# A change to a kernel

A Trainium2 kernel in Tile for eight cores. Each change is traced through the code before it is run; then its result is given, and at the end why.

## The inputs

From the reference program:

~~~python
D_MODEL = 2048
BATCH = 1
SEQ = 256
DEPTH = 2
N_A = DEPTH // 2
N_B = DEPTH - N_A
A_HEADS = 16
Q_LORA = 512
KV_LORA = 512
NOPE_DIM = 128
ROPE_DIM = 64
V_DIM = 128
ROPE_THETA = 10000.0
B_HEADS = 16
B_HEAD_DIM = 128
D_FF = 4 * D_MODEL
Q_BLOCK = 128
NORM_EPS = 1e-6
kernel_name = "yoco_mla_stickbreaking_trunk"
_drawn_inputs = setup_float32
def setup_float32(seed: int = 0) -> dict:
    key = jax.random.key(0)
    ks = jax.random.split(key, 24)
    f32 = jnp.float32
    def w(k, shape, fan_in):
        return jax.random.normal(k, shape, f32) * (fan_in ** -0.5)
    def gain(k, shape):
        return 1.0 + 0.05 * jax.random.normal(k, shape, f32)
    return {
        "x": jax.random.normal(ks[0], (BATCH, SEQ, D_MODEL), f32),
        "a_pre_g": gain(ks[1], (N_A, D_MODEL)),
        "a_post_g": gain(ks[2], (N_A, D_MODEL)),
        "a_w_dq_dkv": w(ks[3], (N_A, D_MODEL, Q_LORA + KV_LORA + ROPE_DIM), D_MODEL),
        "a_q_norm_g": gain(ks[4], (N_A, Q_LORA)),
        "a_kv_norm_g": gain(ks[5], (N_A, KV_LORA)),
        "a_w_uq": w(ks[6], (N_A, Q_LORA, A_HEADS * (NOPE_DIM + ROPE_DIM)), Q_LORA),
        "a_w_ukv": w(ks[7], (N_A, KV_LORA, A_HEADS * (NOPE_DIM + V_DIM)), KV_LORA),
        "a_w_o": w(ks[8], (N_A, A_HEADS * V_DIM, D_MODEL), A_HEADS * V_DIM),
        "kv_norm_g": gain(ks[9], (D_MODEL,)),
        "w_kv_shared": w(ks[10], (D_MODEL, 2 * B_HEADS * B_HEAD_DIM), D_MODEL),
        "b_pre_g": gain(ks[11], (N_B, D_MODEL)),
        "b_post_g": gain(ks[12], (N_B, D_MODEL)),
        "b_w_q": w(ks[13], (N_B, D_MODEL, B_HEADS * B_HEAD_DIM), D_MODEL),
        "b_w_o": w(ks[14], (N_B, B_HEADS * B_HEAD_DIM, D_MODEL), B_HEADS * B_HEAD_DIM),
        "mlp_pre_g": gain(ks[15], (DEPTH, D_MODEL)),
        "mlp_post_g": gain(ks[16], (DEPTH, D_MODEL)),
        "mlp_w_up": w(ks[17], (DEPTH, D_MODEL, D_FF), D_MODEL),
        "mlp_w_down": w(ks[18], (DEPTH, D_FF, D_MODEL), D_FF),
    }
def setup_float32(seed=0):
    import zlib
    import numpy as np
    out = dict(_drawn_inputs(seed))
    spreads = {}
    factors = {'b_pre_g': 6.251}
    for name, (base, spread) in spreads.items():
        noise = np.random.default_rng([zlib.crc32(name.encode()), seed]).standard_normal(out[name].shape)
        drawn = base * np.exp(spread * noise) if base else spread * noise
        out[name] = __import__('jax').numpy.asarray(drawn.astype(out[name].dtype))
    for name, factor in factors.items():
        out[name] = (out[name] * factor).astype(out[name].dtype)
    return out
def setup_inputs():
    return {k: jnp.asarray(v).astype(jnp.bfloat16) for k, v in setup_float32(0).items()}
~~~

## The kernel

This version passes the check below.

~~~python
import numpy as np
import ml_dtypes
import concourse.bass as bass
import concourse.tile as tile
from concourse import mybir
BF = mybir.dt.bfloat16
F32 = mybir.dt.float32
ACT = mybir.ActivationFunctionType
ALU = mybir.AluOpType
AX = mybir.AxisListType
ALL8 = ("core_a", "core_b", "hbm")
EPS = 1e-6
D = 2048
NC_ = 16
NEG = -1.0e30
def input_shard_spec():
    return {
        "a_w_uq": (None, None, ALL8),
        "a_w_ukv": (None, None, ALL8),
        "a_w_o": (None, ALL8, None),
        "b_w_q": (None, None, ALL8),
        "b_w_o": (None, ALL8, None),
        "mlp_w_up": (None, None, ALL8),
        "mlp_w_down": (None, ALL8, None),
    }
def _tables():
    p = np.arange(128)
    ident = np.eye(128, dtype=np.float32)
    ones = np.ones((128, 128), np.float32)
    causal_kq = np.where(p[:, None] > p[None, :], NEG, 0.0)
    causal_qk = np.where(p[None, :] > p[:, None], NEG, 0.0)
    strict_kq = np.where(p[:, None] >= p[None, :], NEG, 0.0)
    sel = (p[:, None] % 16 == np.arange(16)[None, :]).astype(np.float32)
    own = (p[:, None] // 8 == np.arange(16)[None, :]).astype(np.float32)
    tb = np.concatenate([ident, ones, causal_kq, causal_qk, strict_kq, sel, own], axis=1).astype(ml_dtypes.bfloat16)
    pos = np.arange(256, dtype=np.float32)
    inv = (10000.0 ** (-np.arange(0, 64, 2, dtype=np.float32) / 64)).astype(np.float32)
    ang = (pos[:, None] * inv[None, :]).astype(np.float32)
    c, s = np.cos(ang).T, np.sin(ang).T
    cos = np.concatenate([c, c, c, c], axis=0)
    sin = np.concatenate([-s, s, -s, s], axis=0)
    suffix = np.where(p[:, None] > p[None, :], -1.0, 0.0)
    return tb, np.concatenate([cos, sin, suffix], axis=1).astype(np.float32)
class _Pinned:
    def __init__(self, tc, eng):
        self.tc, self.eng, self.last, self.on = tc, eng, None, False
    def __getattr__(self, name):
        f = getattr(self.eng, name)
        def call(*a, **k):
            i = f(*a, **k)
            if self.on and self.last is not None:
                self.tc.add_manual_dep(i.ins, self.last.ins.name,
                                       mybir.DependencyInfo(mybir.DependencyClass.NoSync, mybir.DependencyReason.DATA),
                                       reason="issue order")
            if hasattr(i, "ins"):
                self.last = i
            return i
        return call
def kernel(tc, ins, outs):
    nc = tc.nc
    ins = {k: v[:] for k, v in ins.items()}
    out = outs[0][0]
    V, A, T, P, SY = _Pinned(tc, nc.vector), _Pinned(tc, nc.scalar), nc.tensor, nc.gpsimd, nc.sync
    def pinned(fn, *a):
        V.on = A.on = True
        r = fn(*a)
        V.on = A.on = False
        return r
    tb_np, tf_np = _tables()
    tb_d = nc.inline_tensor(tb_np, name="tbl_b")
    tf_d = nc.inline_tensor(tf_np, name="tbl_f")
    pid = SY.partition_id()
    import contextlib
    es = contextlib.ExitStack()
    with es:
        cst = es.enter_context(tc.sbuf_pool(name="cst", bufs=1))
        wk = es.enter_context(tc.sbuf_pool(name="wk", bufs=2))
        wp = es.enter_context(tc.sbuf_pool(name="wp", bufs=8))
        ea_es = contextlib.ExitStack()
        ea = ea_es.enter_context(tc.sbuf_pool(name="ea", bufs=1))
        pb = es.enter_context(tc.psum_pool(name="pb", bufs=6))
        py = es.enter_context(tc.psum_pool(name="py", bufs=1))
        def ps(dt=F32, cols=512):
            return pb.tile([128, cols], dt, tag="big", name="psb")
        def w_(shape, dt, tag, bufs=None):
            return wk.tile(shape, dt, tag=tag, name=tag, **({"bufs": bufs} if bufs else {}))
        A.preload_act_table_set("natural_log_exp_and_others")
        recent = []
        win = [3]
        def ld(dst, src):
            i = SY.dma_start(out=dst, in_=src)
            window = win[0]
            if len(recent) >= window:
                tc.add_manual_dep(i.ins, recent[-window].ins.name,
                                  mybir.DependencyInfo(mybir.DependencyClass.Sync, mybir.DependencyReason.DATA),
                                  reason="load window")
            recent.append(i)
        def ldw(dst, src, n):
            m = dst.shape[1] // n
            for i in range(n):
                ld(dst[:, m * i:m * i + m], src[:, m * i:m * i + m])
        rows = lambda ap: ap.rearrange("(c p) -> c p", p=128)
        kpf = lambda ap: ap.rearrange("(c p) f -> p c f", p=128)
        x2 = ins["x"][0]
        dq = ins["a_w_dq_dkv"][0]
        tb = cst.tile([128, tb_np.shape[1]], BF, name="tb")
        ident, ones, m_kq, m_qk, m_st, sel, own = (
            tb[:, 0:128], tb[:, 128:256], tb[:, 256:384], tb[:, 384:512], tb[:, 512:640], tb[:, 640:656], tb[:, 656:672])
        g0r = ea.tile([24, 128], BF, name="g0r")
        g1r = ea.tile([128, 128], BF, name="g1r")
        A.dma_start(out=tb[:], in_=tb_d[:, :])
        A.dma_start(out=g0r[0:16, :], in_=rows(ins["a_pre_g"].flatten()))
        tf = cst.tile([128, 640], F32, name="tf")
        cosT, sinT, sufF = tf[:, 0:256], tf[:, 256:512], tf[:, 512:640]
        cf = cst.tile([128, 3, 128], F32, name="cf")
        nonesF, onesF, identF = cf[:, 0, :], cf[:, 1, :], cf[:, 2, :]
        jk = ea.tile([128, 128], BF, name="jk")
        P.memset(jk[:], 0.25)
        P.memset(nonesF, -1.0)
        P.memset(onesF, 1.0)
        xt = [ea.tile([128, D], BF, name=f"x{h}") for h in range(2)]
        wdq = ea.tile([128, 16, 128], BF, name="wdq")
        for k in range(2):
            ld(xt[0][:, 1024 * k:1024 * k + 1024], x2[0:128, 1024 * k:1024 * k + 1024])
        dqc = kpf(dq[:, bass.ds(pid * 128, 128)])
        ldw(wdq[:], dqc, 2)
        wuq = ea.tile([128, 4, 384], BF, name="wuq")
        ld(wuq[:], kpf(ins["a_w_uq"][0]))
        wkr = ea.tile([128, 16, 64], BF, name="wkr")
        ldw(wkr[:], kpf(dq[:, 1024:1088]), 2)
        ld(tf[:, 0:512], tf_d[:, 0:512])
        wukv = ea.tile([128, 4, 2, 256], BF, name="wukv")
        ldw(wukv[:].rearrange("p c h f -> p c (h f)"), kpf(ins["a_w_ukv"][0]), 2)
        for k in range(2):
            ld(xt[1][:, 1024 * k:1024 * k + 1024], x2[128:256, 1024 * k:1024 * k + 1024])
        A.dma_start(out=g0r[16:20, :], in_=rows(ins["a_q_norm_g"].flatten()))
        A.dma_start(out=g0r[20:24, :], in_=rows(ins["a_kv_norm_g"].flatten()))
        P.dma_start(out=g1r[0:16, :], in_=rows(ins["a_post_g"].flatten()))
        P.dma_start(out=g1r[16:48, :], in_=rows(ins["mlp_pre_g"].flatten()))
        P.dma_start(out=g1r[48:80, :], in_=rows(ins["mlp_post_g"].flatten()))
        P.dma_start(out=g1r[80:96, :], in_=rows(ins["kv_norm_g"].flatten()))
        P.dma_start(out=g1r[96:112, :], in_=rows(ins["b_pre_g"].flatten()))
        P.dma_start(out=g1r[112:128, :], in_=rows(ins["b_post_g"].flatten()))
        xo = ea.tile([32, D], BF, name="xo")
        for h in range(2):
            ld(xo[16 * h:16 * h + 16, :], x2[bass.ds(pid * 16 + 128 * h, 16), :])
        wo = [None, None]
        def load_wo(i, pool):
            wo[i] = pool.tile([128, 2, D], BF, name=f"wo{i}")
            src = (ins["a_w_o"] if i == 0 else ins["b_w_o"])[0]
            for j in range(2):
                for k in range(2):
                    ld(wo[i][:, k, 1024 * j:1024 * j + 1024], src[128 * k:128 * k + 128, 1024 * j:1024 * j + 1024])
        load_wo(0, ea)
        ld(sufF, tf_d[:, 512:640])
        up, dn = [[], []], [[], []]
        def load_mlp(l, extra=(), mid=None):
            extra = list(extra)
            for i in range(4):
                t = extra.pop(0) if extra else wp.tile([128, 4096], BF, tag="mw", name=f"up{l}{i}")
                tv = t[:].rearrange("p (c f) -> p c f", c=16)
                ldw(tv, kpf(ins["mlp_w_up"][l][:, 256 * i:256 * i + 256]), 4)
                up[l].append(tv)
            if mid:
                mid()
            for i in range(4):
                t = extra.pop(0) if extra else wp.tile([128, 4096], BF, tag="mw", name=f"dn{l}{i}")
                dn[l].append(t[:].rearrange("p (k f) -> p k f", k=2))
            for j in range(2):
                for i in range(4):
                    src = ins["mlp_w_down"][l][256 * i:256 * i + 256, :].rearrange("(k p) f -> p k f", p=128)
                    for k in range(2):
                        ld(dn[l][i][:, k, 1024 * j:1024 * j + 1024], src[:, k, 1024 * j:1024 * j + 1024])
        load_mlp(0, mid=lambda: win.__setitem__(0, 4))
        lat = [cst.tile([128, 8, 128], BF, name=f"lat{h}") for h in range(2)]
        rsb = [[cst.tile([128, 1024], BF, name=f"rs{h}{j}") for j in range(2)] for h in range(2)]
        agb = [cst.tile([128, 8, 256], BF, name=f"ag{h}") for h in range(2)]
        sgb = [cst.tile([128, 8, 16], F32, name=f"sg{h}") for h in range(2)]
        fin = agb
        hres = [cst.tile([128, 16, 16], F32, name=f"h{h}") for h in range(2)]
        hgn = [cst.tile([128, 16, 16], F32, name=f"hg{h}") for h in range(2)]
        epsc = cst.tile([128, 1], F32, name="epsc")
        V.memset(epsc[:], EPS)
        kr = cst.tile([128, 2, 256], BF, name="kr")
        V.memset(kr[:], 0.0)
        g = cst.tile([128, 152], F32, name="g")
        gg = cst.tile([128, 4, 16], F32, name="gg")
        xT = [ea.tile([128, 16, 128], BF, name=f"xT{h}") for h in range(2)]
        evx = [ea.tile([128, 128], F32, name=f"evx{h}") for h in range(2)]
        rx = [ea.tile([128, 128], F32, name=f"rx{h}") for h in range(2)]
        wqr = ea.tile([128, 4, 2, 64], BF, name="wqr")
        wqx = ea.tile([128, 4, 2, 64], BF, name="wqx")
        qT = cst.tile([128, 2, 256], BF, name="qT")
        qr = cst.tile([128, 256], BF, name="qr")
        kT = cst.tile([128, 2, 256], BF, name="kT")
        vt = [cst.tile([128, 2, 128], BF, name=f"v{h}") for h in range(2)]
        oT = [cst.tile([128, 2, 128], BF, name=f"oT{h}") for h in range(2)]
        ev2 = [cst.tile([128, 16], F32, name=f"ev2{h}") for h in range(2)]
        hid = [cst.tile([128, 8, 128], BF, name=f"hid{h}") for h in range(2)]
        shared = [t[:] for t in lat + rsb[0] + rsb[1] + agb + sgb]
        cc = es.enter_context(tc.collective(replica_groups=[list(range(8))], shared_outs=shared, sems=34))
        slot = iter(cc.sems)
        def send(dst, src, **pat):
            s = next(slot)
            inc = cc.remote_dma_broadcast_einops(dst, src, remote_sem=s, **pat)
            cc.wait_inc(s, inc, acquire=[dst])
        es.enter_context(tc.manual_schedule(engines={mybir.EngineType.PE}))
        gv = lambda i: g[:, 16 * i:16 * i + 16]
        g_apost, g_mpre, g_mpost, g_kvn, g_bpre, g_bpost, g_apre = (
            gv(0), [gv(1), gv(2)], [gv(3), gv(4)], gv(5), gv(6), gv(7), gv(8))
        g_q, g_kv = g[:, 144:148], g[:, 148:152]
        def bct(ap, n=16):
            return ap.unsqueeze(2).to_broadcast([128, ap.shape[1], n])
        def b1(ap, n=2):
            return ap.unsqueeze(1).to_broadcast([128, n, ap.shape[1]])
        def rstd(dst, src, scale, shape, bias=None):
            ln = w_(shape, F32, "ln")
            A.activation(ln[:], src, ACT.Ln, scale=scale, bias=bias[:] if bias is not None else 0.0)
            A.activation(dst, ln[:], ACT.Exp, scale=-0.5)
        ab = lambda ap, a=2: ap.rearrange("p (a b) -> p a b", a=a)
        fl = lambda ap: ap.rearrange("p a b -> p (a b)")
        def e_(shape, dt, tag):
            return ea.tile(shape, dt, tag=tag, name=tag)
        def spin(n):
            pj = py.tile([128, 16, 16], F32, tag="y", name="pyt")
            for _ in range(n):
                T.matmul(pj[:, 0:8, :].rearrange("p a b -> p (a b)"), lhsT=jk[:], rhs=jk[:], start=True, stop=True)
        def gains0():
            pg = ps(BF, 32)
            T.transpose(pg[:, 0:24], g0r[:], ident[0:24, 0:24])
            V.tensor_copy(g[:, 128:144], pg[:, 0:16])
            V.tensor_copy(g[:, 144:152], pg[:, 16:24])
        def gains1():
            pg = ps(BF, 128)
            T.transpose(pg[:], g1r[:], ident)
            V.tensor_copy(g[:, 0:128], pg[:])
            V.tensor_tensor(gg[:, 0, :], g_apost, g_mpre[0], ALU.mult)
            V.tensor_tensor(gg[:, 1, :], g_bpost, g_mpre[1], ALU.mult)
        def x_tr(h):
            for b in range(4):
                p_ = ps(BF, 512)
                for i in range(4):
                    T.transpose(p_[:, 128 * i:128 * i + 128], xt[h][:, 128 * (4 * b + i):128 * (4 * b + i) + 128], ident)
                if b == 3 or h == 0:
                    V.tensor_tensor(xT[h][:, 4 * b:4 * b + 4, :], ab(p_[:], 4), bct(g_apre[:, 4 * b:4 * b + 4], 128), ALU.mult)
                else:
                    for i in range(4):
                        A.activation(xT[h][:, 4 * b + i, :], p_[:, 128 * i:128 * i + 128], ACT.Copy,
                                     scale=g_apre[:, 4 * b + i:4 * b + i + 1])
        lsi = [None, None]
        def latent(h):
            pl = ps()
            for c in range(16):
                T.matmul(pl[:, 0:128], lhsT=wdq[:, c, :], rhs=xT[h][:, c, :], start=c == 0, stop=c == 15)
            ls = w_([128, 128], BF, "ls")
            lsi[h] = V.tensor_copy(ls[:], pl[:, 0:128])
            send(lat[h][:], ls[:], repeat="R p f -> S p R f")
        vxs = [None, None]
        def vx_sq(h):
            vx = w_([128, 2], F32, "vx")
            vxs[h] = vx
            o = agb[h][:].rearrange("p r f -> p (r f)")
            for k in range(2):
                cs = slice(1024 * k, 1024 * k + 1024)
                A.activation(o[:, cs], xt[h][:, cs], ACT.Square, accum_out=vx[:, k:k + 1])
                yield
        def vx_fin(h):
            vx = w_([128, 1], F32, "vxm")
            V.tensor_tensor(vx[:], vxs[h][:, 0:1], vxs[h][:, 1:2], ALU.add)
            V.tensor_scalar(vx[:], vx[:], 1.0 / D, EPS, ALU.mult, ALU.add)
            dg = e_([128, 128], F32, "dg")
            V.tensor_scalar(dg[:], identF, vx[:], None, ALU.mult)
            pv = ps()
            T.matmul(pv[:, 0:128], lhsT=onesF, rhs=dg[:], start=True, stop=True)
            V.tensor_scalar(evx[h][:], pv[:, 0:128], EPS, None, ALU.mult)
            rstd(rx[h][:], pv[:, 0:128], 1.0, [128, 128])
        def krope(h):
            tk = slice(128 * h, 128 * h + 128)
            pk = ps()
            for c in range(16):
                T.matmul(pk[0:64, 0:128], lhsT=wkr[:, c, :], rhs=xT[h][:, c, :], start=c == 0, stop=c == 15)
            yield
            kw = e_([64, 2, 128], F32, "kw")
            V.last, V.on = lgi[h], True
            V.tensor_tensor(kw[:, 0, :], pk[0:64, 0:128], rx[h][0:64, :], ALU.mult)
            V.on = False
            V.tensor_copy(kw[0:32, 1, :], kw[32:64, 0, :])
            V.tensor_copy(kw[32:64, 1, :], kw[0:32, 0, :])
            V.tensor_tensor(kw[:, 0, :], kw[:, 0, :], cosT[0:64, tk], ALU.mult)
            V.tensor_tensor(kw[:, 1, :], kw[:, 1, :], sinT[0:64, tk], ALU.mult)
            V.tensor_tensor(kr[0:64, 0, tk], kw[:, 0, :], kw[:, 1, :], ALU.add)
            V.tensor_copy(kr[64:128, 1, tk], kr[0:64, 0, tk])
            yield
        def prep_uq():
            V.last, V.on = lsi[0], True
            w4 = wuq[:].rearrange("p c (h f) -> p c h f", h=2)
            V.tensor_copy(wqr[:], w4[:, :, :, 128:192])
            V.on = False
            V.tensor_copy(wqx[:, :, :, 0:32], w4[:, :, :, 160:192])
            V.tensor_copy(wqx[:, :, :, 32:64], w4[:, :, :, 128:160])
        def prep_xo():
            po = ps(BF, 512)
            for c in range(16):
                T.transpose(po[:, 32 * c:32 * c + 32], xo[:, 128 * c:128 * c + 128], ident[0:32, 0:32])
            pv = po[:].rearrange("p (c h t) -> p c h t", c=16, h=2)
            for h in range(2):
                V.tensor_copy(hres[h][:], pv[:, :, h, :])
                V.tensor_tensor(hgn[h][:], hres[h][:], bct(g_mpre[0]), ALU.mult)
        lgi = [None, None]
        def qkv_a(h):
            tk = slice(128 * h, 128 * h + 128)
            lg = e_([128, 8, 128], BF, f"lg{h}")
            V.on = A.on = h == 1
            lgi[h] = V.tensor_tensor(lg[:, 0:4, :], lat[h][:, 0:4, :], bct(g_q, 128), ALU.mult)
            sq = e_([128, 8, 128], BF, f"sql{h}")
            A.activation(sq[:], lat[h][:], ACT.Square)
            V.on = A.on = False
            P.tensor_tensor(lg[:, 4:8, :], lat[h][:, 4:8, :], bct(g_kv, 128), ALU.mult)
            pq = ps()
            for j in range(2):
                for c in range(4):
                    T.matmul(pq[:, 128 * j:128 * j + 128], lhsT=wuq[:, c, 192 * j:192 * j + 128], rhs=lg[:, c, :], start=c == 0, stop=c == 3)
            pst = ps()
            for j in range(2):
                for c in range(4):
                    T.matmul(pst[:, 128 * j:128 * j + 128], lhsT=ones, rhs=sq[:, 4 * j + c, :], start=c == 0, stop=c == 3)
            for j, w in enumerate((wqr, wqx)):
                for c in range(4):
                    T.matmul(pq[:, 256 + 128 * j:384 + 128 * j], lhsT=fl(w[:, c, :, :]), rhs=lg[:, c, :], start=c == 0, stop=c == 3)
            ms = e_([128, 2, 128], F32, "ms")
            V.scalar_tensor_tensor(ms[:], ab(pst[:, 0:256]), 1.0 / 512, b1(evx[h][:]), ALU.mult, ALU.add)
            s = e_([128, 2, 128], F32, f"s2{h}")
            ln = e_([128, 2, 128], F32, "lns")
            A.activation(ln[:], ms[:], ACT.Ln)
            A.activation(s[:], ln[:], ACT.Exp, scale=-0.5)
            yield
            pk = ps()
            for j in range(2):
                for c in range(4):
                    T.matmul(pk[:, 128 * j:128 * j + 128], lhsT=wukv[:, c, j, 0:128], rhs=lg[:, 4 + c, :], start=c == 0, stop=c == 3)
            cs = e_([128, 2, 128], F32, "csq")
            P.tensor_tensor(cs[:, 0, :], cosT[:, tk], s[:, 0, :], ALU.mult)
            P.tensor_tensor(cs[:, 1, :], sinT[:, tk], s[:, 0, :], ALU.mult)
            V.on = h == 1
            V.tensor_tensor(qT[:, :, tk], ab(pq[:, 0:256]), s[:, 0:1, :].to_broadcast([128, 2, 128]), ALU.mult)
            V.on = False
            V.tensor_tensor(cs[:], cs[:], ab(pq[:, 256:512]), ALU.mult)
            V.tensor_tensor(qr[:, tk], cs[:, 0, :], cs[:, 1, :], ALU.add)
            V.tensor_tensor(kT[:, :, tk], ab(pk[:, 0:256]), s[:, 1:2, :].to_broadcast([128, 2, 128]), ALU.mult)
            pv = ps()
            for c in range(4):
                T.matmul(pv[:, 0:256], lhsT=lg[:, 4 + c, :], rhs=wukv[:, c, :, 128:256], start=c == 0, stop=c == 3)
            pc = py.tile([128, 16], F32, tag="st", name="pst")
            T.matmul(pc[:, 0:1], lhsT=s[0:1, 1, :], rhs=onesF[0:1, 0:1], start=True, stop=True)
            yield
            col = w_([128, 1], F32, "col")
            A.activation(col[:], pc[:, 0:1], ACT.Copy)
            A.activation(fl(vt[h][:]), pv[:, 0:256], ACT.Copy, scale=col[:])
        def attn_a(h):
            tk = slice(128 * h, 128 * h + 128)
            nk = h + 1
            pS, pT = ps(), ps()
            for j in range(2):
                o = pS[:, 256 * j:256 * j + 128 * nk]
                T.matmul(o, lhsT=qT[:, j, tk], rhs=kT[:, j, 0:128 * nk], start=True, stop=False)
                T.matmul(o, lhsT=qr[:, tk], rhs=kr[:, j, 0:128 * nk], start=False, stop=False)
                T.matmul(pS[:, 256 * j + 128 * h:256 * j + 128 * h + 128], lhsT=ident, rhs=m_qk, start=False, stop=True)
            nm = w_([128, 2], F32, "nm")
            V.tensor_reduce(nm[:], ab(pS[:])[:, :, 0:128 * nk], AX.X, ALU.max, negate=True)
            dm = w_([128, 2, 128], BF, "dm")
            for j in range(2):
                V.tensor_scalar(dm[:, j, :], ident, nm[:, j:j + 1], None, ALU.mult)
            yield
            for kb in range(nk):
                ks = slice(128 * kb, 128 * kb + 128)
                for j in range(2):
                    o = pT[:, 256 * kb + 128 * j:256 * kb + 128 * j + 128]
                    T.matmul(o, lhsT=kT[:, j, ks], rhs=qT[:, j, tk], start=True, stop=False)
                    T.matmul(o, lhsT=kr[:, j, ks], rhs=qr[:, tk], start=False, stop=False)
                    if kb == h:
                        T.matmul(o, lhsT=ident, rhs=m_kq, start=False, stop=False)
                    T.matmul(o, lhsT=ones, rhs=dm[:, j, :], start=False, stop=True)
            pt = w_([128, 512], BF, "pt")
            A.activation(pt[:, 0:256 * nk], pT[:, 0:256 * nk], ACT.Exp, scale=192.0 ** -0.5)
            yield
            po = ps()
            for kb in range(nk):
                T.matmul(po[:, 256:512], lhsT=ones, rhs=pt[:, 256 * kb:256 * kb + 256], start=kb == 0, stop=kb == nk - 1)
            for j in range(2):
                for kb in range(nk):
                    T.matmul(po[:, 128 * j:128 * j + 128], lhsT=vt[kb][:, j, :],
                             rhs=pt[:, 256 * kb + 128 * j:256 * kb + 128 * j + 128], start=kb == 0, stop=kb == nk - 1)
            rs = w_([128, 256], F32, "rsum", 1)
            ln = w_([128, 256], F32, "lsum", 1)
            A.activation(ln[:], po[:, 256:512], ACT.Ln)
            A.activation(rs[:], ln[:], ACT.Exp, scale=-1.0)
            V.tensor_tensor(fl(oT[h][:]), po[:, 0:256], rs[:], ALU.mult)
        def evac_send(h, prods):
            for j in range(2):
                sb = w_([128, 1024], BF, "send", 4)
                pp = [ps(), ps()]
                yield from prods[j](pp)
                A.activation(sb[:, 0:512], pp[0][:], ACT.Copy)
                V.tensor_copy(sb[:, 512:1024], pp[1][:])
                send(rsb[h][j][:], sb[:], rearrange="R (S t) f -> S (R t) f", sizes={"t": 16})
                yield
        def evac_send4(h, prods):
            for j in range(2):
                sb = w_([128, 1024], BF, "send", 4)
                pp = [ps(), ps()]
                gen = prods[j](pp, True)
                for gi in range(2):
                    o = 512 * gi
                    for _ in range(2):
                        next(gen, None)
                    A.activation(sb[:, o:o + 512], pp[gi][:], ACT.Copy)
                    send(rsb[h][j][:, o:o + 512], sb[:, o:o + 512], rearrange="R (S t) f -> S (R t) f", sizes={"t": 16})
                    yield
        def wo_(i, h):
            def mk(pi):
                def mm(pp):
                    for gi in range(2):
                        c0 = 1024 * pi + 512 * gi
                        for j in range(2):
                            T.matmul(pp[gi][:], lhsT=oT[h][:, j, :], rhs=wo[i][:, j, c0:c0 + 512], start=j == 0, stop=j == 1)
                    return iter(())
                return mm
            return evac_send(h, [mk(pi) for pi in range(2)])
        def stat_mm(sq):
            pst = py.tile([128, 16], F32, tag="st", name="pst")
            for c in range(16):
                T.matmul(pst[:], lhsT=ones, rhs=sq[:, c, :], start=c == 0, stop=c == 15)
            return pst
        def post(h, gcrit, gpost, gnext2, mlp, mode):
            pyt = py.tile([128, 16, 16], F32, tag="y", name="pyt")
            sq = w_([128, 16, 16], BF, "sq")
            t1 = w_([128, 16, 16], F32, "t1")
            pst = py.tile([128, 16], F32, tag="st", name="pst")
            def part_sum(j):
                for c in range(8 * j, 8 * j + 8):
                    T.matmul(pst[:], lhsT=ones, rhs=sq[:, c, :], start=c == 0, stop=c == 15)
            for j in range(2):
                cs = slice(8 * j, 8 * j + 8)
                for c in range(8 * j, 8 * j + 8):
                    T.matmul(pyt[:, c, :], lhsT=rsb[h][j][:, 128 * (c % 8):128 * (c % 8) + 128], rhs=sel, start=True, stop=True)
                if j == 1:
                    part_sum(0)
                A.activation(sq[:, cs, :], pyt[:, cs, :], ACT.Square)
                V.tensor_tensor(t1[:, cs, :], pyt[:, cs, :], bct(gcrit[:, cs]), ALU.mult)
                yield
            part_sum(1)
            r = w_([128, 16], F32, "r")
            if mlp:
                ms = w_([128, 16], F32, "msp")
                V.scalar_tensor_tensor(ms[:], pst[:], 1.0 / D, ev2[h][:], ALU.mult, ALU.add)
                rstd(r[:], ms[:], 1.0, [128, 16])
            else:
                rstd(r[:], pst[:], 1.0 / D, [128, 16], epsc)
            rb = b1(r[:], 16)
            V.tensor_tensor(t1[:], t1[:], rb, ALU.mult)
            hb = w_([128, 256], BF, "hb")
            hb3 = hb[:].rearrange("p (c t) -> p c t", c=16)
            V.tensor_tensor(hb3, t1[:], hgn[h][:] if mode == "mlp" else hres[h][:], ALU.add)
            send(agb[h][:], hb[:], repeat="R p f -> S p R f")
            if mode == "mlp":
                t2 = w_([128, 16, 16], F32, "t2")
                V.on = True
                V.tensor_tensor(t2[:], pyt[:], bct(gpost), ALU.mult)
                V.tensor_tensor(t2[:], t2[:], rb, ALU.mult)
                V.tensor_tensor(hres[h][:], t2[:], hres[h][:], ALU.add)
                V.on = False
            else:
                V.tensor_tensor(hres[h][:], t1[:], hres[h][:], ALU.add)
            sq2 = w_([128, 16, 16], BF, "sq")
            A.activation(sq2[:], hres[h][:], ACT.Square)
            yield
            pst2 = stat_mm(sq2)
            if mode == "mlp":
                v = w_([128, 16], F32, "v")
                V.tensor_scalar(v[:], pst2[:], 1.0 / D, EPS, ALU.mult, ALU.add)
                V.scalar_tensor_tensor(ev2[h][:], v[:], EPS, v[:], ALU.mult, ALU.mult)
            else:
                sr = w_([128, 16], F32, "sr")
                rstd(sr[:], pst2[:], 1.0 / D, [128, 16], epsc)
                send(sgb[h][:], sr[:], repeat="R p f -> S p R f")
                V.tensor_tensor(hgn[h][:], hres[h][:], bct(gnext2), ALU.mult)
        hTs, evc = [None, None], [None, None]
        def fin_prep(h):
            hp = hgn[h][:].rearrange("p a b -> p (a b)")
            V.tensor_copy(hp.rearrange("p (e t c) -> p c e t", e=2, c=8), hres[h][:].rearrange("p (c e) t -> p c e t", e=2))
            yield
            pf = ps(F32, 256)
            for e in range(2):
                T.matmul(pf[:, 128 * e:128 * e + 128], lhsT=hp[:, 128 * e:128 * e + 128], rhs=identF, start=True, stop=True)
            hTs[h] = w_([128, 256], F32, "hT")
            V.tensor_copy(hTs[h][:], pf[:])
            evc[h] = w_([128, 1], F32, "evc")
            tmp = w_([128, 16], F32, "v")
            V.scalar_tensor_tensor(tmp[:], ev2[h][:], 1.0, own, ALU.mult, ALU.mult, accum_out=evc[h][:])
        def fin_(h, g_, splits):
            pyt = py.tile([128, 16, 16], F32, tag="y", name="pyt")
            pst = py.tile([128, 16], F32, tag="st", name="pst")
            sq = w_([128, 16, 16], BF, "sq")
            t1 = w_([128, 256], F32, "t1")
            t1v = t1[:].rearrange("p (e t c) -> p c e t", e=2, c=8)
            c0 = 0
            for c1 in splits:
                for c in range(c0, c1):
                    T.matmul(pyt[:, c, :], lhsT=rsb[h][c // 8][:, 128 * (c % 8):128 * (c % 8) + 128], rhs=sel, start=True, stop=True)
                A.activation(sq[:, c0:c1, :], pyt[:, c0:c1, :], ACT.Square)
                V.tensor_tensor(t1v[:, c0 // 2:c1 // 2], pyt[:, c0:c1, :].rearrange("p (c e) t -> p c e t", e=2),
                                bct(g_[:, c0:c1]).rearrange("p (c e) t -> p c e t", e=2), ALU.mult)
                yield
                for c in range(c0, c1):
                    T.matmul(pst[:], lhsT=ones, rhs=sq[:, c, :], start=c == 0, stop=c == 15)
                c0 = c1
            pf = ps(F32, 256)
            for e in range(2):
                T.matmul(pf[:, 128 * e:128 * e + 128], lhsT=t1[:, 128 * e:128 * e + 128], rhs=identF, start=True, stop=True)
            tmp = w_([128, 16], F32, "v")
            vc = w_([128, 1], F32, "vc")
            V.scalar_tensor_tensor(tmp[:], pst[:], 1.0 / D, own, ALU.mult, ALU.mult, accum_out=vc[:])
            lc, rc = w_([128, 1], F32, "lc"), w_([128, 1], F32, "rc")
            A.activation(lc[:], vc[:], ACT.Ln, bias=evc[h][:])
            A.activation(rc[:], lc[:], ACT.Exp, scale=-0.5)
            fs = w_([128, 256], BF, "fs")
            V.scalar_tensor_tensor(fs[:], pf[:], rc[:], hTs[h][:], ALU.mult, ALU.add)
            dst = out[128 * h:128 * h + 128, :].rearrange("(r t) (c f) -> (t c) r f", t=16, f=256)
            n = 64 if h == 0 else 32
            for k in range(128 // n):
                q = slice(n * k, n * k + n)
                send(fin[h][q], fs[q, :], repeat="R p f -> S p R f")
                (SY if k % 2 == 0 else A).dma_start(out=dst[q], in_=fin[h][q])
        def hsrc(h, c):
            return agb[h][:].rearrange("p r (c t) -> p r c t", c=16)[:, :, c, :]
        def r8(ap):
            return ap.rearrange("p (r t) -> p r t", r=8)
        def up_(l, h):
            for q in range(2):
                p_ = ps()
                for j in range(4):
                    n = 4 * q + j
                    for c in range(16):
                        T.matmul(r8(p_[:, 128 * j:128 * j + 128]),
                                 lhsT=up[l][n // 2][:, c, 128 * (n % 2):128 * (n % 2) + 128], rhs=hsrc(h, c),
                                 start=c == 0, stop=c == 15)
                        if c == 7:
                            yield
                    if j == 3:
                        rl = w_([128, 512], F32, "rl")
                        A.activation(rl[:], p_[:], ACT.Relu)
                        V.tensor_tensor(fl(hid[h][:, 4 * q:4 * q + 4, :]), rl[:], p_[:], ALU.mult)
                    yield
        def down_(l, h, last=False):
            def mk(pi):
                def mm(pp, by_group=False):
                    order = [(0, 0), (1, 0), (0, 1), (1, 1)] if pi == 0 and not by_group else [(0, 0), (0, 1), (1, 0), (1, 1)]
                    for n, (gi, kh) in enumerate(order):
                        c0 = 1024 * pi + 512 * gi
                        for k in range(4 * kh, 4 * kh + 4):
                            T.matmul(pp[gi][:], lhsT=hid[h][:, k, :], rhs=dn[l][k // 2][:, k % 2, c0:c0 + 512],
                                     start=k == 0, stop=k == 7)
                        if n < 3 or by_group:
                            yield
                return mm
            return (evac_send4 if last else evac_send)(h, [mk(pi) for pi in range(2)])
        def prep_b():
            for c in range(16):
                V.on = A.on = True
                V.tensor_scalar(wq[:, c, :], wq[:, c, :], g_bpre[:, c:c + 1], 128.0 ** -0.5, ALU.mult, ALU.mult)
                V.tensor_scalar(wkv[:, c, :, :], wkv[:, c, :, :], g_kvn[:, c:c + 1], None, ALU.mult)
                V.on = A.on = False
                yield
        def qkv_b(h):
            tk = slice(128 * h, 128 * h + 128)
            sb = b1(sgb[h][:].rearrange("p r t -> p (r t)"))
            p1 = ps()
            specs = [(0, wq, None, 0), (1, wq, None, 1), (2, wkv, 0, 0), (3, wkv, 0, 1), (0, wkv, 1, 0), (1, wkv, 1, 1)]
            for n, (i, w, sec, hd) in enumerate(specs):
                if n == 4:
                    p2 = ps()
                p_ = p1 if n < 4 else p2
                for c in range(16):
                    l = w[:, c, 128 * hd:128 * hd + 128] if sec is None else w[:, c, sec, 128 * hd:128 * hd + 128]
                    T.matmul(r8(p_[:, 128 * i:128 * i + 128]), lhsT=l, rhs=hsrc(h, c), start=c == 0, stop=c == 15)
                    if c == 7:
                        yield
                if n == 3:
                    V.tensor_tensor(qT[:, :, tk], ab(p1[:, 0:256]), sb, ALU.mult)
                    V.tensor_tensor(kT[:, :, tk], ab(p1[:, 256:512]), sb, ALU.mult)
                yield
            vT = w_([128, 2, 128], BF, "vT")
            V.tensor_tensor(vT[:], ab(p2[:, 0:256]), sb, ALU.mult)
            yield
            p3 = ps(BF, 256)
            for j in range(2):
                T.transpose(p3[:, 128 * j:128 * j + 128], vT[:, j, :], ident)
            A.activation(fl(vt[h][:]), p3[:], ACT.Copy)
        def attn_b(h):
            tk = slice(128 * h, 128 * h + 128)
            nk = h + 1
            W = 256 * nk
            pz = ps()
            for kb in range(nk):
                for j in range(2):
                    o = pz[:, 256 * kb + 128 * j:256 * kb + 128 * j + 128]
                    T.matmul(o, lhsT=kT[:, j, 128 * kb:128 * kb + 128], rhs=qT[:, j, tk], start=True, stop=kb != h)
                    if kb == h:
                        T.matmul(o, lhsT=ident, rhs=m_st, start=False, stop=True)
            z = pz[:, 0:W]
            az = w_([128, 512], F32, "az", 1)
            A.activation(az[:, 0:W], z, ACT.Abs)
            A.activation(az[:, 0:W], az[:, 0:W], ACT.Exp, scale=-1.0)
            A.activation(az[:, 0:W], az[:, 0:W], ACT.Ln, bias=1.0)
            sp = w_([128, 512], F32, "sp", 1)
            V.scalar_tensor_tensor(sp[:, 0:W], z, 0.0, az[:, 0:W], ALU.max, ALU.add)
            zl = w_([128, 512], F32, "zl", 1)
            V.scalar_tensor_tensor(zl[:, 0:W], z, 0.0, az[:, 0:W], ALU.min, ALU.subtract)
            yield
            pu = ps()
            for kb in range(nk):
                o = pu[:, 256 * kb:256 * kb + 256]
                T.matmul(o, lhsT=sufF, rhs=sp[:, 256 * kb:256 * kb + 256], start=True, stop=kb == nk - 1)
                if kb < nk - 1:
                    T.matmul(o, lhsT=nonesF, rhs=sp[:, 256:512], start=False, stop=True)
            V.tensor_tensor(zl[:, 0:W], zl[:, 0:W], pu[:, 0:W], ALU.add)
            pt = w_([128, 512], BF, "pt")
            A.activation(pt[:, 0:W], zl[:, 0:W], ACT.Exp)
            yield
            po = ps()
            for j in range(2):
                for kb in range(nk):
                    T.matmul(po[:, 128 * j:128 * j + 128], lhsT=vt[kb][:, j, :],
                             rhs=pt[:, 256 * kb + 128 * j:256 * kb + 128 * j + 128], start=kb == 0, stop=kb == nk - 1)
            V.tensor_copy(fl(oT[h][:]), po[:, 0:256])
        def run(*gs):
            for q in gs:
                for _ in q:
                    pass
        def step(q, n=1):
            for _ in range(n):
                next(q, None)
        def weave(main, at):
            k = 0
            for _ in main:
                for q in at.get(k, ()):
                    next(q, None)
                k += 1
        def every(bg, n, m, at=None):
            t = {k: list(v) for k, v in (at or {}).items()}
            for k in range(0, m, n):
                t.setdefault(k, []).append(bg)
            return t
        V.tensor_copy(identF, ident)
        vq = [vx_sq(h) for h in range(2)]
        spin(28)
        gains0()
        run(vq[0])
        x_tr(0)
        spin(6)
        latent(0)
        spin(8)
        vx_fin(0)
        prep_uq()
        kr_ = [krope(h) for h in range(2)]
        qa = [qkv_a(h) for h in range(2)]
        aa = [attn_a(h) for h in range(2)]
        step(kr_[0])
        spin(12)
        step(qa[0])
        run(kr_[0])
        step(qa[0])
        x_tr(1)
        run(qa[0])
        step(aa[0])
        step(aa[0])
        pinned(step, vq[1])
        latent(1)
        run(aa[0])
        pinned(run, vq[1])
        step(kr_[1])
        gains1()
        prep_xo()
        w0 = wo_(0, 0)
        run(w0)
        spin(4)
        vx_fin(1)
        spin(16)
        step(qa[1])
        mkpost = lambda l, h: post(h, gg[:, l, :], g_apost if l == 0 else g_bpost, None, False, "mlp")
        p0, p1 = mkpost(0, 0), mkpost(0, 1)
        step(p0)
        run(kr_[1])
        step(qa[1])
        step(p0)
        run(qa[1])
        step(p0)
        step(aa[1])
        step(aa[1])
        run(aa[1])
        u = up_(0, 0)
        step(u, 4)
        run(wo_(0, 1))
        run(p0)
        ea_es.close()
        la = es.enter_context(tc.sbuf_pool(name="la", bufs=1, reuse_waits="tile"))
        wq = la.tile([128, 16, 256], BF, name="wq")
        wkv = la.tile([128, 16, 2, 256], BF, name="wkv")
        ldw(wq[:], kpf(ins["b_w_q"][0]), 4)
        for j in range(2):
            ldw(wkv[:, :, j, :], kpf(ins["w_kv_shared"][:, bass.ds(pid * 256 + 2048 * j, 256)]), 4)
        load_wo(1, la)
        weave(u, {4: [p1], 6: [p1], 8: [p1]})
        load_mlp(1, [la.tile([128, 4096], BF, name=f"mwx{i}") for i in range(3)])
        weave(down_(0, 0), {1: [p1]})
        pbg = prep_b()
        q0 = post(0, g_mpost[0], g_mpost[0], g_mpre[1], True, "b")
        weave(up_(0, 1), every(pbg, 1, 16, {3: [q0], 5: [q0], 7: [q0]}))
        run(pbg)
        weave(down_(0, 1), {0: [q0], 1: [q0]})
        q1 = post(1, g_mpost[0], g_mpost[0], g_mpre[1], True, "b")
        k0, k1 = qkv_b(0), qkv_b(1)
        ab0, ab1 = attn_b(0), attn_b(1)
        step(k0, 3)
        step(q1)
        step(k0, 2)
        step(q1)
        step(k0, 1)
        step(q1)
        step(k0, 2)
        step(ab0)
        step(k0, 4)
        step(ab0)
        run(k0)
        step(q1)
        step(k1, 2)
        run(ab0, q1)
        run(wo_(1, 0))
        p0 = mkpost(1, 0)
        step(k1, 5)
        step(p0)
        step(k1, 1)
        step(p0)
        step(k1, 1)
        step(p0)
        step(ab1)
        run(k1)
        u = up_(1, 0)
        step(u, 2)
        step(ab1)
        step(u, 2)
        step(p0)
        run(ab1)
        step(u, 2)
        run(wo_(1, 1))
        p1 = mkpost(1, 1)
        weave(u, {4: [p1], 5: [p1], 7: [p1]})
        weave(down_(1, 0), {3: [p1], 4: [p1]})
        f0 = fin_(0, g_mpost[1], (8, 16))
        fp = [fin_prep(h) for h in range(2)]
        weave(up_(1, 1), {0: [fp[0]], 1: [fp[0]], 3: [f0], 5: [f0], 7: [f0], 9: [fp[1]], 11: [fp[1]]})
        run(*fp, f0)
        run(down_(1, 1, True))
        run(fin_(1, g_mpost[1], (8, 12, 16)))
~~~

## The check

Each version is built for the chip and then run in the instruction-level simulator with its race detector on. The run must end, and the outputs must be finite and agree with the reference within bounds. A version can fail by a data race, a semaphore race, a deadlock, NaN or inf, wrong values, a read of memory that it has not written, or a refusal by the build. The simulator fills memory that was never written with NaN and refuses most reads of bytes that still belong to an earlier tile. Tile gives a tile its slot at its first write; tiles of one tag take their slots in the order in which the code first writes them, while other ready work may be reordered; a deadlock over slots is found when the kernel is built.

## Change 1, to the kernel above

~~~diff
--- before.py
+++ after.py
@@ -222,9 +222,9 @@
         def e_(shape, dt, tag):
             return ea.tile(shape, dt, tag=tag, name=tag)
         def spin(n):
-            pj = py.tile([128, 16, 16], F32, tag="y", name="pyt")
+            pj = ps()
             for _ in range(n):
-                T.matmul(pj[:, 0:8, :].rearrange("p a b -> p (a b)"), lhsT=jk[:], rhs=jk[:], start=True, stop=True)
+                T.matmul(pj[:, 0:128], lhsT=jk[:], rhs=jk[:], start=True, stop=True)
         def gains0():
             pg = ps(BF, 32)
             T.transpose(pg[:, 0:24], g0r[:], ident[0:24, 0:24])
@@ -270,10 +270,12 @@
             V.tensor_scalar(vx[:], vx[:], 1.0 / D, EPS, ALU.mult, ALU.add)
             dg = e_([128, 128], F32, "dg")
             V.tensor_scalar(dg[:], identF, vx[:], None, ALU.mult)
+            yield
             pv = ps()
             T.matmul(pv[:, 0:128], lhsT=onesF, rhs=dg[:], start=True, stop=True)
             V.tensor_scalar(evx[h][:], pv[:, 0:128], EPS, None, ALU.mult)
             rstd(rx[h][:], pv[:, 0:128], 1.0, [128, 128])
+            yield
         def krope(h):
             tk = slice(128 * h, 128 * h + 128)
             pk = ps()
@@ -316,10 +318,12 @@
             A.activation(sq[:], lat[h][:], ACT.Square)
             V.on = A.on = False
             P.tensor_tensor(lg[:, 4:8, :], lat[h][:, 4:8, :], bct(g_kv, 128), ALU.mult)
+            yield
             pq = ps()
             for j in range(2):
                 for c in range(4):
                     T.matmul(pq[:, 128 * j:128 * j + 128], lhsT=wuq[:, c, 192 * j:192 * j + 128], rhs=lg[:, c, :], start=c == 0, stop=c == 3)
+            yield
             pst = ps()
             for j in range(2):
                 for c in range(4):
@@ -347,14 +351,14 @@
             V.tensor_tensor(cs[:], cs[:], ab(pq[:, 256:512]), ALU.mult)
             V.tensor_tensor(qr[:, tk], cs[:, 0, :], cs[:, 1, :], ALU.add)
             V.tensor_tensor(kT[:, :, tk], ab(pk[:, 0:256]), s[:, 1:2, :].to_broadcast([128, 2, 128]), ALU.mult)
+            yield
             pv = ps()
             for c in range(4):
                 T.matmul(pv[:, 0:256], lhsT=lg[:, 4 + c, :], rhs=wukv[:, c, :, 128:256], start=c == 0, stop=c == 3)
-            pc = py.tile([128, 16], F32, tag="st", name="pst")
-            T.matmul(pc[:, 0:1], lhsT=s[0:1, 1, :], rhs=onesF[0:1, 0:1], start=True, stop=True)
+            T.matmul(pv[:, 256:257], lhsT=s[0:1, 1, :], rhs=onesF[0:1, 0:1], start=True, stop=True)
             yield
             col = w_([128, 1], F32, "col")
-            A.activation(col[:], pc[:, 0:1], ACT.Copy)
+            A.activation(col[:], pv[:, 256:257], ACT.Copy)
             A.activation(fl(vt[h][:]), pv[:, 0:256], ACT.Copy, scale=col[:])
         def attn_a(h):
             tk = slice(128 * h, 128 * h + 128)
@@ -366,7 +370,9 @@
                 T.matmul(o, lhsT=qr[:, tk], rhs=kr[:, j, 0:128 * nk], start=False, stop=False)
                 T.matmul(pS[:, 256 * j + 128 * h:256 * j + 128 * h + 128], lhsT=ident, rhs=m_qk, start=False, stop=True)
             nm = w_([128, 2], F32, "nm")
+            V.on = h == 1
             V.tensor_reduce(nm[:], ab(pS[:])[:, :, 0:128 * nk], AX.X, ALU.max, negate=True)
+            V.on = False
             dm = w_([128, 2, 128], BF, "dm")
             for j in range(2):
                 V.tensor_scalar(dm[:, j, :], ident, nm[:, j:j + 1], None, ALU.mult)
@@ -660,16 +666,17 @@
         spin(6)
         latent(0)
         spin(8)
-        vx_fin(0)
+        vf = [vx_fin(h) for h in range(2)]
+        run(vf[0])
         prep_uq()
         kr_ = [krope(h) for h in range(2)]
         qa = [qkv_a(h) for h in range(2)]
         aa = [attn_a(h) for h in range(2)]
         step(kr_[0])
         spin(12)
-        step(qa[0])
+        step(qa[0], 3)
         run(kr_[0])
-        step(qa[0])
+        step(qa[0], 2)
         x_tr(1)
         run(qa[0])
         step(aa[0])
@@ -679,24 +686,28 @@
         run(aa[0])
         pinned(run, vq[1])
         step(kr_[1])
+        step(vf[1])
         gains1()
         prep_xo()
         w0 = wo_(0, 0)
         run(w0)
-        spin(4)
-        vx_fin(1)
-        spin(16)
-        step(qa[1])
+        run(vf[1])
+        spin(18)
+        step(qa[1], 2)
         mkpost = lambda l, h: post(h, gg[:, l, :], g_apost if l == 0 else g_bpost, None, False, "mlp")
         p0, p1 = mkpost(0, 0), mkpost(0, 1)
         step(p0)
+        step(qa[1])
         run(kr_[1])
         step(qa[1])
         step(p0)
+        step(qa[1])
+        step(p0)
         run(qa[1])
-        step(p0)
         step(aa[1])
+        spin(16)
         step(aa[1])
+        spin(10)
         run(aa[1])
         u = up_(0, 0)
         step(u, 4)
~~~

### Trace

1. The hunks in order.
   - `spin`: its tile moves from `py` tag "y" to `pb` tag "big"; it writes columns 0:128 of that bank.
   - `vx_fin` becomes a generator with yields after `dg` and at the end.
   - `qkv_a`: new yields after the `lg` gpsimd multiply, after the first `pq` matmuls and after `kT`.
   - `qkv_a`: the one-column product moves from tag "st" to `pv[:, 256:257]`, and `col` reads it there.
   - `attn_a`: for h == 1 the `tensor_reduce` is pinned behind the last vector instruction.
   - Driver: `vf` list, `step(qa[0], 3)` and `step(qa[0], 2)`; `vf[1]` split; `qa[1]`, `kr_[1]` and `p0` interleaved anew; spins 18, 16 and 10.

2. Yield counts. `qkv_a` now has five yields: after `lg`, after the first `pq` matmuls, after `s`, after `kT`, after the `pv` column.
   - For h=0: 3, then 2, then `run` does the tail.
   - For h=1: 2, 1, 1, 1, then `run`. Every part is emitted once.
   - `post` reaches three yields: `p0` is stepped three times, and the later `run(p0)` emits `stat_mm`.
   - `vf[0]` runs whole; `vf[1]` is stepped once and then run. No part is dropped.

3. Are producers emitted before consumers?
   - `vx_fin(1)` starts by reading `vxs[1][:, 0:1]` and `[:, 1:2]`; `step(vf[1])` follows `pinned(run, vq[1])`, so both accumulator columns have been written.
   - `evx[1]` and `rx[1]` are written in `run(vf[1])`. `evx[1]` is read in the third part of `qa[1]`, and `rx[1]` in the second part of `kr_[1]`; both come later.
   - `V.last, V.on = lgi[h], True` needs `lgi`. The first part of `qa` sets it before `run(kr_[0])` and before `run(kr_[1])`.
   - `wqr` and `wqx` come from `prep_uq`, before `qa[0]`.
   - `attn_a(1)` reads `kr`, `qr`, `kT` and `vt[1]` only after `run(kr_[1])` and `run(qa[1])`.
   - In the third step of `p0`, `gg` and `hgn[0]` come from `gains1` and `prep_xo`, already emitted. All reads follow their writes.

4. Could six "big" slots run out? PE runs in code order under `manual_schedule`, so a first write that finds all six slots held by tiles that need later PE work before they are freed would block it. Live tiles by hand:
   - `spin(28)`: 1, with no reader, freed after its last matmul. `x_tr(0)`: four tiles, each read in its own trip.
   - `step(kr_[0])`: `pk` open, 1; with `spin(12)`, 2.
   - `step(qa[0], 3)`: `pq` open and `pst` within; at most 3 while the krope `pk` is held. `run(kr_[0])` closes that one.
   - `step(qa[0], 2)`: `pk` beside `pq`, both finished by `kT`; then `pv`, 1 live across the yield.
   - `x_tr(1)`: `pv` plus the four transposed tiles, each read in its own trip; 5 even if none were freed.
   - Middle: the krope(1) `pk` stays open over `gains1`, `prep_xo`, `w0` (two tiles per trip), `run(vf[1])` and `spin(18)`. The readers of all those inner tiles are already emitted, so they free without later PE work.
   - `step(qa[1], 2)`: `pk` and `pq`, 2; third part adds `pst`, 3; `run(kr_[1])` closes `pk`; fourth part adds its own `pk`; fifth leaves `pv` alone.
   - `aa[1]`: `pS` is read before its yield, then `spin(16)`, `pT` read before its yield, `spin(10)`, `po`. `pT` is created with `pS` but takes its slot only at its first write, after `spin(16)`.
   At no point does an open tile with a later reader stand among six held ones. The slots suffice.

5. Tags "y" and "st", one slot each. `spin` formerly took "y" and `pc` took "st". In the new order the first "y" tile is `p0`'s `pyt`, and the first "st" write is `part_sum(0)` in its second step. `spin(16)` and `spin(10)` now run while `p0` still owns both tiles, or shortly after their reads; since spin is in "big", it does not ask for "y". Likewise the fifth part of `qa[1]` falls between `part_sum(0)` and `part_sum(1)`: an "st" tile there would wait for `p0`'s `pst`, whose next matmuls come later on PE. With the column in `pv`, that wait does not exist. The two edits fit together.

6. The column in `pv`'s bank. Does `start=True` on `pv[:, 256:257]` damage columns 0:256? The Trainium skill's PSUM page says the first matmul of a group clears the written-bits of the whole bank, not the data. The four-trip accumulation into 0:256 has already finished, and no later matmul accumulates into that bank, so the values stand. The column itself is overwritten, as it should be. The contraction has one row, while the earlier writes use all 128 rows: could two row tiles hit the bank together? The full-height matmul occupies every row group, including the one-row matmul's, and the skill's TensorE page says matmuls start and complete in program order. The hazard named for PSUM is between different row tiles of one tiling mode, which this is not. Both readers are ScalarE, ordered after the matmuls by the tile's dependencies. Columns 256:257 lie inside the 512 fp32 bank. This place closes.

7. The new pin. At `step(aa[1])` the last vector instruction traced is `tensor_tensor(hres[h][:], t2[:], hres[h][:], ALU.add)` from `p0`, as the tail of `qa[1]` uses only ScalarE. That add depends on `pyt`, `r` and `hres`, all produced earlier in code, and on nothing from `aa[1]`. `V.on` is cleared right after the reduce and before any yield. The pin on `qT` for h == 1 now points at krope(1)'s last copy, also earlier. Every added edge goes backward in code order, so these edges alone form no cycle.

8. Single-slot SBUF tags. `dg`, `kw`, `ms`, `lns` and `csq` for h=1 are first written after the h=0 readers were emitted. `dg` for h=1 stays held from `step(vf[1])` to `run(vf[1])`; nothing between writes tag "dg". `jk` lives in `ea`, and the last spin precedes `ea_es.close()`.

9. Sends. The order remains `lat`, `rsb[0]`, then `agb[0]` in `p0`'s third step, then `rsb[1]`; the count taken from the 34 semaphores is unchanged. `agb[1]` serves as square scratch, but a peer sends into it only after this core's `rsb[1]`, which depends on `evx[1]` and hence on those squares. `agb[0]` is covered the same way through `evx[0]`. No new overlap arises.

10. Weighing: the riskiest access is the one-row fp32 matmul into `pv`'s bank, closed by the finished group before it and in-order matmuls. The next is slot pressure, closed by the count in step 4. A pass is forecast.

Verdict before the run: it passes the check (chance of passing: 90 in 100).

### Result

The version passed the check.

## Why change 1 passed

A near version deadlocked:

~~~text
concourse.bass_interp.DeadlockException: Deadlock detected!
Tile pst_740 (needed by I-741, InstMatmult from kernel.py::359) is waiting for a slot of tag 'st' of pool 'py' (bufs=1); all of that tag's slots are held by pst_659.
If the tiles on a line above must be live at the same time, raise bufs= for their tag or give some of them another tag.
Core 0, ins I-742, InstMatmult from kernel.py::448 deadlocked waiting for instruction I-741, InstMatmult from kernel.py::359 to start in instruction I-742
Core 0, ins I-743, InstMatmult from kernel.py::448 deadlocked waiting for instruction I-742, InstMatmult from kernel.py::448 to start in instruction I-743
[cut]
~~~

From that version to this one:

~~~diff
--- before.py
+++ after.py
@@ -223,7 +223,7 @@
             return ea.tile(shape, dt, tag=tag, name=tag)
         def spin(n):
-            pj = py.tile([128, 16, 16], F32, tag="y", name="pyt")
+            pj = ps()
             for _ in range(n):
-                T.matmul(pj[:, 0:8, :].rearrange("p a b -> p (a b)"), lhsT=jk[:], rhs=jk[:], start=True, stop=True)
+                T.matmul(pj[:, 0:128], lhsT=jk[:], rhs=jk[:], start=True, stop=True)
         def gains0():
             pg = ps(BF, 32)
@@ -356,9 +356,8 @@
             for c in range(4):
                 T.matmul(pv[:, 0:256], lhsT=lg[:, 4 + c, :], rhs=wukv[:, c, :, 128:256], start=c == 0, stop=c == 3)
-            pc = py.tile([128, 16], F32, tag="st", name="pst")
-            T.matmul(pc[:, 0:1], lhsT=s[0:1, 1, :], rhs=onesF[0:1, 0:1], start=True, stop=True)
+            T.matmul(pv[:, 256:257], lhsT=s[0:1, 1, :], rhs=onesF[0:1, 0:1], start=True, stop=True)
             yield
             col = w_([128, 1], F32, "col")
-            A.activation(col[:], pc[:, 0:1], ACT.Copy)
+            A.activation(col[:], pv[:, 256:257], ACT.Copy)
             A.activation(fl(vt[h][:]), pv[:, 0:256], ACT.Copy, scale=col[:])
         def attn_a(h):
~~~

The weak point is the order in the driver: the second `step(p0)` emits `part_sum(0)`, then `step(qa[1])` emits `pv` and its one-column product, and only the next `step(p0)` emits `part_sum(1)`. The tensor engine issues in code order under `manual_schedule`, and tag 'st' of pool `py` has one slot.

In the near version the column was `pc`, an 'st' tile. Its message says `pst_740`, needed by I-741, waits for the slot held by `pst_659`, while I-742 cannot start before I-741. By the emission order, `pst_659` is `p0`'s `pst`. Counted on from the second hunk's header, kernel.py::359 is the `pc` matmul and kernel.py::448 the matmul in `part_sum`, so I-742, the next after I-741, is the first matmul of `part_sum(1)`. That sum must finish and be read before the slot is free, so the cycle closes.

`T.matmul(pv[:, 256:257], ...)` asks for no 'st' slot. The other hunk takes `spin` off tag "y", which the message does not name. The deciding rule comes from the code and the message: one slot plus in-order issue.

The kernel before the change also used `pc`, but there `step(qa[1])` wrote it before `part_sum(0)`. The slot's release then needed only the ScalarE read, not a later matmul.

Sharing `pv`'s bank is sound for the data: by the Trainium skill's PSUM page, `first_mm` clears bits, not data, and the sum into 0:256 is finished. The pairing of a one-row with a full-height matmul in one bank is not run on a chip.

The trace in hindsight. The forecast was right. Step 5 decided it: it placed the fifth part of `qa[1]` between `part_sum(0)` and `part_sum(1)` and saw that an "st" tile there would wait on matmuls issued later, which is the near version's message. Step 3 is wrong in one detail: `gg` is read as `gcrit` in the first two steps of `p0`, not in the third, which reads `hgn[0]` and `gpost`. Its conclusion stands, as `gains1` is emitted before `p0`'s first step. The five yields of `qkv_a`, the three of `post` and the slot counts hold on recount. The pass settles the slot counts of step 4 and the backward pins of step 7 for the build. Step 6's remark on row groups goes beyond the printed measurements for tiles of different height; the simulator's pass leaves that open on the chip.

To carry over. When steps of two generators are re-interleaved on an in-order engine, check each single-slot tag they share: a first write placed between two matmul halves of the tile that holds the slot deadlocks.
